# A change to a kernel

A Trainium2 kernel in Tile. Each change is traced through the code before it is run; then its result is given, and at the end why.

## The inputs

From the reference program:

~~~python
D_MODEL = 1024
BATCH = 1
SEQ = 512
DEPTH = 2
CHUNK = 64
N_META = 16
SB_HEADS = 8
SB_HEAD_DIM = 64
SB_WIDTH = SB_HEADS * SB_HEAD_DIM
CONV_CH = D_MODEL // 2
CONV_K = 31
D_FF = 2816
Q_BLOCK = 128
NORM_EPS = 1e-6
LN_EPS = 1e-5
IN_SIZES = [SB_WIDTH, SB_WIDTH, SB_WIDTH, CONV_CH, CONV_CH, D_MODEL, D_MODEL]
IN_SPLITS = [int(s) for s in np.cumsum(IN_SIZES)[:-1]]
IN_WIDTH = int(sum(IN_SIZES))
kernel_name = "hybrid_stickbreak_conformer_macaron"
_drawn_inputs = setup_inputs
def setup_inputs(seed: int = 0) -> dict:
    key = jax.random.key(seed)
    ks = iter(jax.random.split(key, 32))
    def w(shape, fan_in, scale=1.0):
        return jax.random.normal(next(ks), shape, jnp.float32) * (scale * fan_in ** -0.5)
    def gain(shape):
        return 1.0 + 0.05 * jax.random.normal(next(ks), shape, jnp.float32)
    def bias(shape):
        return 0.02 * jax.random.normal(next(ks), shape, jnp.float32)
    L_ = DEPTH
    return {
        "x": jax.random.normal(next(ks), (BATCH, SEQ, D_MODEL), jnp.float32),
        "meta": jax.random.normal(next(ks), (N_META, D_MODEL), jnp.float32),
        "ffn1_norm": gain((L_, D_MODEL)),
        "ffn1_w_gate": w((L_, D_MODEL, D_FF), D_MODEL),
        "ffn1_w_up": w((L_, D_MODEL, D_FF), D_MODEL),
        "ffn1_w_down": w((L_, D_FF, D_MODEL), D_FF),
        "mix_norm": gain((L_, D_MODEL)),
        "w_in": w((L_, D_MODEL, IN_WIDTH), D_MODEL),
        "w_attn_out": w((L_, SB_WIDTH, D_MODEL), SB_WIDTH),
        "conv_w": w((L_, CONV_K, CONV_CH), CONV_K),
        "conv_b": bias((L_, CONV_CH)),
        "conv_ln_g": gain((L_, CONV_CH)),
        "conv_ln_b": bias((L_, CONV_CH)),
        "w_conv_out": w((L_, CONV_CH, D_MODEL), CONV_CH),
        "w_out": w((L_, D_MODEL, D_MODEL), D_MODEL),
        "ffn2_norm": gain((L_, D_MODEL)),
        "ffn2_w_gate": w((L_, D_MODEL, D_FF), D_MODEL),
        "ffn2_w_up": w((L_, D_MODEL, D_FF), D_MODEL),
        "ffn2_w_down": w((L_, D_FF, D_MODEL), D_FF),
        "final_norm": gain((D_MODEL,)),
    }
def setup_inputs(seed=0):
    import zlib
    import numpy as np
    out = dict(_drawn_inputs(seed))
    spreads = {}
    factors = {'conv_b': 3.641, 'conv_ln_b': 6.856}
    for name, (base, spread) in spreads.items():
        noise = np.random.default_rng([zlib.crc32(name.encode()), seed]).standard_normal(out[name].shape)
        drawn = base * np.exp(spread * noise) if base else spread * noise
        out[name] = __import__('jax').numpy.asarray(drawn.astype(out[name].dtype))
    for name, factor in factors.items():
        out[name] = (out[name] * factor).astype(out[name].dtype)
    return out
~~~

## The kernel

This version passes the check below. Parts that the changes do not touch are left out, as marked.

~~~python
from contextlib import ExitStack, contextmanager
import concourse.bass as bass
import concourse.tile as tile
from concourse import mybir
from concourse._compat import with_exitstack
F32 = mybir.dt.float32
F32R = mybir.dt.float32r
BF16 = mybir.dt.bfloat16
AF = mybir.ActivationFunctionType
ALU = mybir.AluOpType
P = 128
D = 1024
SEQ = 512
META = 16
T = SEQ + META
HALF = T // 2
KD = D // P
DEPTH = 2
DFF = 2816
KF = DFF // P
GROUPS = ((0, 4), (4, 10), (10, 16), (16, 22))
PLAIN = 2
ORDER = (0, 4, 1, 5, 2, 6, 3, 7)
CONV = 512
TAPS = 31
PAD = TAPS - 1
LATE = 1000000
EARLY = 3000
CONV_STEP = 4
GS_FILL = ((0,), (1,), (2,3), (4,5, 6, 7))
NEG = -1e30
N_NORM = 3 * DEPTH * KD + KD
C_CONVB = N_NORM
C_LNG = C_CONVB + DEPTH * 4
C_LNB = C_LNG + DEPTH * 4
C_CONVW = C_LNB + DEPTH * 4
N_PAR = C_CONVW + DEPTH * 4 * TAPS
C_ID = 0
C_TRI = 128
C_MASK = 256
C_L4 = 496
C_MS = 752
N_CONST = 784
@with_exitstack
def kernel_body(ctx, tc, hT, par, const, wg1, wu1, wd1, win, wao, wco, wout, wg2, wu2, wd2, out):
    nc = tc.nc
    act, dve, pool, pe = nc.scalar, nc.vector, nc.gpsimd, nc.tensor
    cst = ctx.enter_context(tc.tile_pool(name="cst", bufs=1))
    hpool = ctx.enter_context(tc.tile_pool(name="hpool", bufs=1))
    upool = ctx.enter_context(tc.tile_pool(name="upool", bufs=1))
    wpool = ctx.enter_context(tc.tile_pool(name="wpool", bufs=1))
    npool = ctx.enter_context(tc.tile_pool(name="npool", bufs=1))
    spool = ctx.enter_context(tc.tile_pool(name="spool", bufs=1))
    def f(ap):
        return ap.bitcast(F32)
    def split(x, hi, lo):
        act.copy(hi, x)
        dve.tensor_tensor(out=lo, in0=x, in1=f(hi), op=ALU.subtract)
    @contextmanager
    def priority(offset):
        old = tc.cur_priority
        tc.cur_priority = max(0, old + offset)
        yield
        tc.cur_priority = old
    NOSYNC = mybir.DependencyInfo(mybir.DependencyClass.NoSync, mybir.DependencyReason.DATA)
    SETS = {AF.Ln: "natural_log_exp_and_others", AF.Exp: "natural_log_exp_and_others",
            AF.Silu: "silu_and_others", AF.Sigmoid: "sigmoid_and_others"}
    table = {"set": None, "load": None, "acts": []}
    def fn(out, in_, func, **kw):
        need = SETS[func]
        if table["set"] != need:
            load = act.preload_act_table_set(need)
            for p in table["acts"]:
                tc.add_manual_dep(load.ins, p.ins.name, NOSYNC, reason="table order")
            table.update(set=need, load=load, acts=[])
        i = act.activation(out, in_, func, **kw)
        tc.add_manual_dep(i.ins, table["load"].ins.name, NOSYNC, reason="table order")
        table["acts"].append(i)
    QUAD = ("w11", "s1", "s2", "w21", "s3", "w22", "s4")
    RAW_OF = {"w11": (0, 0), "w22": (1, 1), "w12": (0, 1), "w21": (1, 0)}
    DONE = {"w11": ("w11",), "s1": (), "s2": (), "w21": (), "s3": ("s3",), "w22": ("w22",), "s4": ("s1", "w21")}
    FULL, XO = "full", "x"
    def pv(ps, mode):
        return ps[:, :, :HALF] if mode == FULL else ps[:, 0, :SEQ]
    def sv(t, mode):
        return t[:, :T].rearrange("p (a b) -> p a b", a=2) if mode == FULL else t[:, META:T]
    def ranges(mode):
        return ((0, 0, HALF), (1, HALF, HALF)) if mode == FULL else ((0, META, SEQ),)
    def tri(t, mode):
        return t[:, :T] if mode == FULL else t[:, META:T]
    units = []
    for l in range(DEPTH):
        for fi, (wg, wu, wd) in enumerate(((wg1, wu1, wd1), (wg2, wu2, wd2))):
            if fi == 1:
                for i in range(4):
                    units += [(("b", l, i), win[l, 16 + i], 8), (("a", l, i), win[l, 12 + i], 8)]
                for i in range(4):
                    units += [(("q", l, i), win[l, i], 8), (("k", l, i), win[l, 4 + i], 8), (("v", l, i), win[l, 8 + i], 8)]
                    if i:
                        units += [(("gs", l, j), win[l, 20 + j], 8) for j in GS_FILL[i - 1]]
                units += [(("gs", l, j), win[l, 20 + j], 8) for j in GS_FILL[3]]
                units += [(("ao", l, jj), wao[l, jj], 8) for jj in range(4)]
                units += [(("gc", l, j), win[l, 28 + j], 8) for j in range(8)]
                units += [(("co", l, jj), wco[l, jj], 8) for jj in range(4)]
                units += [(("wo", l, j), wout[l, j], 8) for j in ORDER]
            for m in range(PLAIN):
                units += [((f"g{fi}", l, m), wg[l, m], 8), ((f"u{fi}", l, m), wu[l, m], 8)]
            m = PLAIN
            for gi, (m0, m1) in enumerate(GROUPS):
                while m < m1:
                    units += [((n, fi, l, m), (wg[l], wu[l], m), n) for n in QUAD]
                    m += 2
                units += [((f"d{fi}", l, gi, j), wd[l, j, :, m0:m1], m1 - m0) for j in ORDER]
    LOOK = 3
    RAW = 3
    state = {"prep": 0, "use": 0, "fetch": 0, "out": 0, "sums": 0, "raw": 1}
    ready, raws = {}, {}
    quads = {"pool": None, "of": None}
    def pieces(n, block=None):
        key, src, nk = units[n]
        if nk in QUAD:
            wg, wu, m = src
            k, c = RAW_OF[block or nk]
            return [(4 * e, 4 * e + 4, w[m + c, :, 4 * k:4 * k + 4]) for e, w in enumerate((wg, wu))]
        return [(a, b, src[:, a:b]) for a, b in (((0, 2), (2, nk)) if n == 0 else ((0, nk),))]
    fetches = []
    for n, (key, src, nk) in enumerate(units):
        if nk == "w11":
            fetches += [n, n + 5, n + 3]
        elif nk not in QUAD:
            fetches.append(n)
    def fetch():
        while state["fetch"] < len(fetches) and state["out"] < state["raw"]:
            n = fetches[state["fetch"]]
            state["fetch"] += 1
            state["out"] += 1
            raw = wpool.tile([P, 8, P], F32, tag="wr", bufs=RAW, name="wr")
            for a, b, src in pieces(n):
                nc.sync.dma_start(raw[:, a:b], src)
            raws[units[n][0]] = raw
    def fetch_sums():
        n = state["sums"]
        while n < len(units) and units[n][2] != "w11":
            n += 1
        if n == len(units) or units[n][0][1:3] != quads["of"]:
            return
        state["sums"] = n + 1
        _, *at = units[n][0]
        for name, first in (("s1", "w11"), ("s3", "w22")):
            t = quads["pool"].tile([P, 8, P], F32, tag=name, bufs=2, name=name)
            for a, b, src in pieces(n, first):
                nc.sync.dma_start(t[:, a:b], src)
            for a, b, src in pieces(n, "w12"):
                pool.dma_start(t[:, a:b], src, accum_op=ALU.add)
            raws[(name, *at)] = t
    def prep_unit():
        n = state["prep"]
        key, src, nk = units[n]
        state["prep"] += 1
        fetch()
        hi = wpool.tile([P, 8, P], F32R, tag="wh", bufs=4, name="wh")
        lo = wpool.tile([P, 8, P], F32R, tag="wl", bufs=4, name="wl")
        ready[key] = (hi, lo)
        if nk not in QUAD:
            raw = raws.pop(key)
            for a, b in ((0, 2), (2, nk)) if n == 0 else ((0, nk),):
                split(raw[:, a:b], hi[:, a:b], lo[:, a:b])
            state["out"] -= 1
        else:
            at = key[1:]
            if nk == "w11":
                fetch_sums()
            if nk in ("s2", "s4"):
                x, y = raws[("s1", *at)], raws[("w22" if nk == "s2" else "w21", *at)]
                dve.tensor_tensor(out=x, in0=x, in1=y, op=ALU.add)
            split(raws[("s1" if nk in ("s2", "s4") else nk, *at)], hi, lo)
            for d in DONE[nk]:
                del raws[(d, *at)]
                state["out"] -= d in RAW_OF
        if state["raw"] > 1:
            fetch()
    def unit(*key):
        while state["prep"] < min(len(units), state["use"] + 1 + LOOK):
            if units[state["prep"]][2] in QUAD and quads["pool"] is None:
                break
            prep_unit()
        assert units[state["use"]][0] == key, (units[state["use"]][0], key)
        state["use"] += 1
        return ready.pop(key)
    def gemm(ps, w, k0, nk, xs, mode, a=0, b=None):
        hi, lo = w
        for k in range(a, nk if b is None else b):
            xh, xl = xs[k]
            for pi, (wt, xt) in enumerate(((hi, xh), (hi, xl), (lo, xh))):
                for c, s, n in ranges(mode):
                    pe.matmul(ps[:, c, :n], wt[:, k0 + k, :], xt[:, s:s + n],
                              start=(k == 0 and pi == 0), stop=(k == nk - 1 and pi == 2))
    prm = cst.tile([P, N_PAR], F32, name="prm")
    nc.sync.dma_start(prm, par)
    h = [hpool.tile([P, T], F32, name=f"h{k}") for k in range(KD)]
    for n, k in enumerate(ORDER):
        nc.sync.dma_start(h[k], hT[:, k])
        if n in (0, 3):
            prep_unit()
    state["raw"] = RAW
    neg = cst.tile([P, N_NORM], F32, name="neg")
    dve.tensor_scalar(out=neg, in0=prm[:, :N_NORM], scalar1=-1.0, scalar2=None, op0=ALU.mult)
    cc = cst.tile([P, N_CONST], F32, name="cc")
    nc.sync.dma_start(cc, const)
    ident = cc[:, C_ID:C_ID + P]
    ones = cst.tile([P, P], F32, name="ones")
    pool.memset(ones, 1.0)
    onesm = cst.tile([P, P], F32R, name="onesm")
    dve.tensor_scalar(out=onesm, in0=ones, scalar1=-1.0, scalar2=None, op0=ALU.mult)
    trir = cst.tile([P, P], F32R, name="trir")
    dve.tensor_copy(trir, cc[:, C_TRI:C_TRI + P])
    identb = cst.tile([P, P], BF16, name="identb")
    dve.tensor_copy(identb, ident)
    maskb = cst.tile([P, 240], BF16, name="maskb")
    dve.tensor_copy(maskb, cc[:, C_MASK:C_MASK + 240])
    masksb = cst.tile([64, 32], BF16, name="masksb")
    dve.tensor_copy(masksb, cc[:64, C_MS:C_MS + 32])
    l4 = cc[:64, C_L4:C_L4 + 2 * P]
    bias = cst.tile([P, 4], F32, name="bias")
# ... lines 225 to 228 left out
    B_ONE, B_ZERO = bias[:, 2:3], bias[:, 3:4]
    def col(c):
        return prm[:, c:c + 1]
    def prepare(tp, k, ncol, st, mode=FULL, alloc=None):
        hk = tri(h[k], mode)
        uh = upool.tile([P, T], F32R, tag=f"uh{k}", bufs=1, name=f"uh{k}")
        ul = upool.tile([P, T], F32R, tag=f"ul{k}", bufs=1, name=f"ul{k}")
        act.activation(tri(uh, mode), hk, AF.Copy, scale=col(ncol + k))
        dve.scalar_tensor_tensor(out=tri(ul, mode), in0=hk, scalar=col(ncol + k), in1=f(tri(uh, mode)),
                                 op0=ALU.mult, op1=ALU.subtract)
        st.setdefault("u", {})[k] = (uh, ul)
        squares(tp, k, st, mode)
        st["ncol"] = ncol
        if alloc is not None and 0 <= k - 4 < 3:
            sums(alloc, k - 4, st, mode)
    def squares(tp, k, st, mode):
        hk = tri(h[k], mode)
        sq = tp.tile([P, T], F32, tag="nt", bufs=3, name="sq")
        act.activation(tri(sq, mode), hk, AF.Square)
        n = st["n"] = st.get("n", -1) + 1
        if n == 0:
            st["sq0"] = sq
        else:
            if n == 1:
                st["sum"] = npool.tile([P, T], F32, tag="nsum", bufs=1, name="nsum")
            a = st["sq0"] if n == 1 else st["sum"]
            eng = dve if n >= KD - 2 else pool
            eng.tensor_tensor(out=tri(st["sum"], mode), in0=tri(a, mode), in1=tri(sq, mode), op=ALU.add)
    def halves(mode):
        TH = (T if mode == FULL else SEQ) // 2
        return slice(T - 2 * TH, T - TH), slice(T - TH, T)
    def two(t, mode):
        TH = (T if mode == FULL else SEQ) // 2
        return t[:, :2 * TH].rearrange("p (a b) -> p a b", a=2)
    def stile(kk, name):
        sp, tag, bufs = ((spool, "sa", 8), (spool, "sa", 8), (spool, "sb", 4), (quads["pool"], "sc", 4))[kk]
        return sp.tile([P, T], F32R, tag=tag, bufs=bufs, name=name)
    def sums(alloc, kk, st, mode):
        a, b, ncol = kk, kk + 4, st["ncol"]
        t1, t2 = halves(mode)
        ga, gb, na = col(ncol + a), col(ncol + b), neg[:, ncol + a:ncol + a + 1]
        t, r1, r2 = (two(alloc(), mode) for _ in range(3))
        act.activation(t[:, 1], h[b][:, t2], AF.Copy, scale=gb)
        act.activation(t[:, 0], h[a][:, t2], AF.Copy, scale=ga)
        for o, x, g, y, op in ((r1[:, 0], h[a][:, t2], ga, t[:, 1], ALU.subtract),
                               (r1[:, 1], h[a][:, t1], na, r1[:, 0], ALU.add),
                               (r2[:, 0], h[a][:, t1], ga, t[:, 0], ALU.subtract),
                               (r2[:, 1], h[b][:, t1], gb, r1[:, 1], ALU.add)):
            dve.scalar_tensor_tensor(out=o, in0=x, scalar=g, in1=y, op0=ALU.mult, op1=op)
        parts = []
        for r in (r1, r2):
            hi, lo = (two(stile(kk, n), mode) for n in ("sh", "sl"))
            split(r, hi, lo)
            parts.append((hi, lo))
        st.setdefault("S", {})[kk] = parts
    def rstd_from(tp, src, ps, n, eps, epscol, mode, dst):
        for b, s, w in ranges(mode):
            pe.matmul(ps[:, b, :w], ones, src[:, s:s + w], start=True, stop=True)
        x, y = (tp.tile([P, T], F32, tag="nt", bufs=3, name="nt") for _ in range(2))
        rsqrt(sv(dst, mode), sv(x, mode), sv(y, mode), pv(ps, mode), n, eps, epscol)
    def rsqrt(r, x, y, ps, n, eps, epscol):
        fn(r, ps, AF.Ln, bias=bias[:, epscol:epscol + 1], scale=1.0 / n)
        fn(r, r, AF.Exp, bias=B_ZERO, scale=-0.5)
        dve.tensor_scalar(out=x, in0=ps, scalar1=1.0 / n, scalar2=eps, op0=ALU.mult, op1=ALU.add)
        dve.tensor_tensor(out=y, in0=r, in1=r, op=ALU.mult)
        dve.scalar_tensor_tensor(out=y, in0=y, scalar=-0.5, in1=x, op0=ALU.mult, op1=ALU.mult)
        dve.scalar_tensor_tensor(out=r, in0=y, scalar=1.5, in1=r, op0=ALU.add, op1=ALU.mult)
    def rms_rstd(tp, st, ps, mode):
        dst = npool.tile([P, T], F32, tag="rstd", bufs=1, name="rstd")
        rstd_from(tp, st["sum"], ps, D, 1e-6, 0, mode, dst)
        return dst
    def finish(fp, ptile, w, nk, xs):
        W = SEQ // 2
        st, mode, k = fin, XO, KD - 1
        pn = ptile("pb")
        sq = fp.tile([P, SEQ], F32, tag="nt", bufs=3, name="sq")
        rs = []
        for b in range(2):
            c = slice(META + b * W, META + b * W + W)
            o = slice(b * W, b * W + W)
            pd = ptile()
            hi, lo = w
            for kk in range(nk):
                xh, xl = xs[kk]
                for pi, (wt, xt) in enumerate(((hi, xh), (hi, xl), (lo, xh))):
                    pe.matmul(pd[:, 0, :W], wt[:, kk, :], xt[:, c], start=(kk == 0 and pi == 0),
                              stop=(kk == nk - 1 and pi == 2))
            if b == 0:
                for e in range(2):
                    pe.matmul(pn[:, e, :W], ones, st["sum"][:, META + e * W:META + e * W + W], start=True, stop=False)
            hk = h[k][:, c]
            dve.scalar_tensor_tensor(out=hk, in0=pd[:, 0, :W], scalar=0.5, in1=hk, op0=ALU.mult, op1=ALU.add)
            act.activation(sq[:, o], hk, AF.Square)
            act.activation(fin["hg"][:, k, o], hk, AF.Copy, scale=col(3 * DEPTH * KD + k))
            pe.matmul(pn[:, b, :W], ones, sq[:, o], start=False, stop=True)
            r, x, y = (fp.tile([P, W], F32, tag=f"f{n}", bufs=2, name=f"f{n}") for n in "rxy")
            rsqrt(r, x, y, pn[:, b, :W], D, 1e-6, 0)
            rs.append((o, r))
        for o, r in rs:
            for k0, k1, eng, q in ((0, 3, dve, nc.sync), (3, 6, dve, nc.scalar), (6, 8, pool, nc.sync)):
                t = fin["hg"][:, k0:k1, o]
                eng.tensor_tensor(out=t, in0=t, in1=r.unsqueeze(1).to_broadcast([P, k1 - k0, W]), op=ALU.mult)
                q.dma_start(out[k0:k1, :, o].rearrange("k p t -> p k t"), t)
    fin = {}
    def finish_prepare(fp, k, alloc):
        if not fin:
            fin["hg"] = fp.tile([P, KD, SEQ], F32, tag="hg", bufs=1, name="hg")
        act.activation(fin["hg"][:, k, :], tri(h[k], XO), AF.Copy, scale=col(3 * DEPTH * KD + k))
        squares(fp, k, fin, XO)
    def ffn(l, fi, st, mode, after):
        TH = (T if mode == FULL else SEQ) // 2
        t0 = T - 2 * TH
        toks = halves(mode)
        with tc.tile_pool(name=f"ffn{l}{fi}", bufs=1, reuse_waits="tile") as fp, \
                tc.tile_pool(name=f"psf{l}{fi}", bufs=2, space=bass.MemoryType.PSUM, reuse_waits="tile") as psp:
            a_parts = {}
            norm = {}
            def gtile():
                return fp.tile([P, T], F32, tag="g", bufs=3, name="g")
            first = not st
            if first:
                for k in ORDER:
                    prepare(fp, k, 0, st)
            def ptile(tag="ps"):
                return psp.tile([P, 2, 512], F32, tag=tag, bufs=2 if tag == "ps" else 1, name="p" + tag[-1])
            def parts(u, m):
                if m >= GROUPS[-1][0]:
                    pool.tensor_tensor(out=tri(u, mode), in0=tri(u, mode), in1=tri(norm["r"], mode), op=ALU.mult)
                ah = fp.tile([P, T], F32R, tag="ah", bufs=6, name="ah")
                al = fp.tile([P, T], F32R, tag="al", bufs=6, name="al")
                split(tri(u, mode), tri(ah, mode), tri(al, mode))
                a_parts[m] = (ah, al)
            def plain(tag, key, m):
                ps = ptile(tag)
                hi, lo = unit(f"{key}{fi}", l, m)
                for k in ORDER:
                    xh, xl = st["u"][k]
                    for pi, (wt, xt) in enumerate(((hi, xh), (hi, xl), (lo, xh))):
                        for e, s in enumerate(toks):
                            pe.matmul(ps[:, e, :TH], wt[:, k, :], xt[:, s], start=(k == ORDER[0] and pi == 0),
                                      stop=(k == ORDER[-1] and pi == 2))
                return ps
            def th(t):
                return t[:, t0:T].rearrange("p (a b) -> p a b", a=2)
            def gate_up(m):
                pg = plain("pe" if m else "ps", "g", m)[:, :, :TH]
                if m == 0:
                    norm["r"] = rms_rstd(fp, st, ptile("pb"), mode)
                pu = plain("pb" if m else "ps", "u", m)[:, :, :TH]
                g = gtile()
                u = fp.tile([P, T], F32, tag="up", bufs=3, name="up")
                dve.tensor_tensor(out=th(g), in0=pg, in1=th(norm["r"]), op=ALU.mult)
                fn(tri(g, mode), tri(g, mode), AF.Silu)
                dve.tensor_tensor(out=th(u), in0=pu, in1=th(g), op=ALU.mult)
                parts(u, m)
            late = []
            def quad(sp, m):
                S = st["S"]
                def x(t, k):
                    return [tuple(p[:, toks[t]] for p in st["u"][kk + 4 * k]) for kk in range(KD // 2)]
                def sx(i):
                    return [tuple(p[:, i % 2] for p in S[kk][i // 2]) for kk in range(KD // 2)]
                def products(ps, name, xs, start=False):
                    hi, lo = unit(name, fi, l, m)
                    for e in range(2):
                        for kk, (xh, xl) in enumerate(xs):
                            for pi, (wt, xt) in enumerate(((hi, xh), (hi, xl), (lo, xh))):
                                pe.matmul(ps[:, e, :TH], wt[:, 4 * e + kk, :], xt, start=start and kk == 0 and pi == 0,
                                          stop=kk == 3 and pi == 2, skip_group_check=True)
                def v(t):
                    return t[:, :, :TH]
                g = [gtile() for _ in range(2)]
                u = [fp.tile([P, T], F32, tag="up", bufs=3, name="up") for _ in range(2)]
                def out(c, n, t):
                    s = toks[t]
                    dve.tensor_tensor(out=g[n][:, s], in0=c[:, 0, :TH], in1=norm["r"][:, s], op=ALU.mult)
                    fn(g[n][:, s], g[n][:, s], AF.Silu)
                    dve.tensor_tensor(out=u[n][:, s], in0=c[:, 1, :TH], in1=g[n][:, s], op=ALU.mult)
                A = ptile()
                products(A, "w11", x(0, 0), True)
                B = ptile("pb")
                act.copy(v(B), v(A))
                G = ptile()
                products(G, "s1", sx(0), True)
                q = sp.tile([P, 2, TH], F32, tag="q", bufs=2, name="q")
                act.copy(q, v(G))
                while late:
                    parts(*late.pop())
                products(B, "s2", sx(1))
                E = ptile("pe")
                dve.scalar_tensor_tensor(out=v(E), in0=v(B), scalar=-1.0, in1=q, op0=ALU.mult, op1=ALU.add)
                products(A, "w21", x(0, 1))
                out(A, 0, 0)
                products(B, "s3", sx(2))
                c22 = sp.tile([P, 2, TH], F32, tag="c22", bufs=2, name="c22")
                dve.scalar_tensor_tensor(out=c22, in0=v(B), scalar=-1.0, in1=q, op0=ALU.mult, op1=ALU.add)
                products(E, "w22", sx(3))
                out(c22, 1, 1)
                out(E, 1, 0)
                parts(u[1], m + 1)
                products(B, "s4", x(1, 1))
                out(B, 0, 1)
                late.append((u[0], m))
            def down(gi, tp=None):
                while late:
                    parts(*late.pop())
                m0, m1 = GROUPS[gi]
                last = gi == len(GROUPS) - 1
                xs = [a_parts[m] for m in range(m0, m1)]
                nk = m1 - m0
                tags = ("ps", "ps", "pb", "pe")
                def update(j, pd):
                    if last:
                        dve.scalar_tensor_tensor(out=sv(h[j], mode), in0=pv(pd, mode), scalar=0.5, in1=sv(h[j], mode),
                                                 op0=ALU.mult, op1=ALU.add)
                        after(tp, j, gtile)
                        return
                    t = fp.tile([P, T], F32, tag="nt", bufs=3, name="dt")
                    dve.scalar_tensor_tensor(out=sv(t, mode), in0=pv(pd, mode), scalar=0.5, in1=sv(norm["r"], mode),
                                             op0=ALU.mult, op1=ALU.mult)
                    pool.tensor_tensor(out=tri(h[j], mode), in0=tri(h[j], mode), in1=tri(t, mode), op=ALU.add)
                ws = [unit(f"d{fi}", l, gi, j) for j in ORDER[:2]]
                pds = [ptile() for j in range(2)]
                for k0, k1 in ((0, nk - 2), (nk - 2, nk)):
                    for j in range(2):
                        gemm(pds[j], ws[j], 0, nk, xs, mode, k0, k1)
                for n in range(2):
                    update(ORDER[n], pds[n])
                for n, j in list(enumerate(ORDER))[2:]:
                    if last and after is finish_prepare and j == KD - 1:
                        finish(tp, ptile, unit(f"d{fi}", l, gi, j), nk, xs)
                        break
                    pd = ptile(tags[n % 4])
                    gemm(pd, unit(f"d{fi}", l, gi, j), 0, nk, xs, mode)
                    update(j, pd)
            with tc.tile_pool(name=f"quad{l}{fi}", bufs=1, reuse_waits="tile") as sp:
                quads.update(pool=sp, of=(fi, l))
                fetch_sums()
                for m in range(PLAIN):
                    if m == 0:
                        for kk in range(0 if first else 3, 4):
                            sums(gtile, kk, st, mode)
                    gate_up(m)
                m = PLAIN
                for gi, (m0, m1) in enumerate(GROUPS):
                    while m < m1:
                        quad(sp, m)
                        m += 2
                    if gi < len(GROUPS) - 1:
                        down(gi)
                quads["pool"] = None
            with tc.tile_pool(name=f"tail{l}{fi}", bufs=1, reuse_waits="tile") as tp:
                down(len(GROUPS) - 1, tp)
    PIECES = ((3, 272, 256, 0), (2, 256, 272, 112), (1, 128, 400, 112), (0, 16, 512, 128))
    def mixer(l, st, omode, after):
        last = omode == XO
        with ExitStack() as es:
            bp = es.enter_context(tc.tile_pool(name=f"mix{l}", bufs=1, reuse_waits="tile"))
# ... lines 487 to 489 left out
            def gemm_b(psp, w, k0, nk, xs, mode):
                hi, lo = w
                if psp is None:
                    z = ztile()
                    outs = [(z[:, b, :n], slice(s, s + n)) for b, s, n in ranges(mode)]
                else:
                    outs = [(psp.tile([P, 512], F32, tag="ps", name="ps")[:, :s.stop - s.start], s) for s in halves[mode]]
                for n, k in enumerate(ORDER if xs is u else range(nk)):
                    xh, xl = xs[k]
                    for pi, (wt, xt) in enumerate(((hi, xh), (hi, xl), (lo, xh))):
                        for ps, s in outs:
                            pe.matmul(ps, wt[:, k0 + k, :], xt[:, s], start=(n == 0 and pi == 0),
                                      stop=(n == nk - 1 and pi == 2))
                return outs
            def times(dst, outs, other, d0=0, taps=CONV_STEP):
                for ps, s in outs:
                    i = dve.tensor_tensor(out=dst[:, d0 + s.start:d0 + s.stop], in0=ps, in1=other[:, s], op=ALU.mult)
                last_evac[0] = i
                conv_some(taps, i)
# ... lines 509 to 511 left out
            def conv_some(n, behind):
                with priority(LATE):
                    while n and todo and todo[0][0] < len(uc):
                        i, k = todo.pop(0)
                        w0 = C_CONVW + (l * 4 + i) * TAPS
                        if k == 0:
                            ylist.append(bp.tile([P, PAD + T], F32, tag="cv", bufs=5, name=f"y{i}"))
# ... lines 519 to 525 left out
                        tc.add_manual_dep(t.ins, behind.ins.name, NOSYNC, reason="convolution in the gaps")
                        n -= 1
            def project(psp, *key, mode=FULL):
                return gemm_b(psp, unit(*key), 0, KD, u, mode)
            with tc.tile_pool(name=f"psm{l}", bufs=3, space=bass.MemoryType.PSUM, reuse_waits="tile") as psp, \
                    tc.tile_pool(name=f"psz{l}", bufs=2, space=bass.MemoryType.PSUM, reuse_waits="tile") as psz:
                def ztile():
                    return psz.tile([P, 2, 512], F32, tag="z", name="z")
                with tc.tile_pool(name=f"glu{l}", bufs=1, reuse_waits="tile") as glu:
                    for i in range(4):
                        outs = project(None, "b", l, i)
                        if i == 0:
                            rs["r"] = npool.tile([P, T], F32, tag="rstd", bufs=1, name="rstd")
                            rstd_from(glu, st["sum"], ztile(), D, 1e-6, 0, FULL, rs["r"])
                        t = glu.tile([P, T], F32, tag="tmp", bufs=3, name="tmp")
                        times(t, outs, rs["r"])
                        fn(t, t, AF.Sigmoid)
                        c = bp.tile([P, PAD + T], F32, tag="cv", bufs=5, name=f"uc{i}")
# ... lines 544 to 548 left out
                def gate_sb(j):
                    g = spool.tile([P, T], F32, tag="sa", bufs=8, name=f"gs{j}")
                    times(g, project(psp, "gs", l, j, mode=omode), rs["r"])
                    gates.append(g)
                o_parts = []
                with tc.tile_pool(name=f"att{l}", bufs=1, reuse_waits="tile") as ap_:
                    def qkv(i):
                        ts = []
                        for nm, s, mode in (("q", 0.125, omode), ("k", 1.0, FULL), ("v", 1.0, FULL)):
                            t = spool.tile([P, T], F32, tag="sb", bufs=4, name=nm + "f")
                            for ps, c in project(psp, nm, l, i, mode=mode):
                                ev = dve.scalar_tensor_tensor(out=t[:, c], in0=ps, scalar=s, in1=rs["r"][:, c],
                                                              op0=ALU.mult, op1=ALU.mult)
                            conv_some(CONV_STEP, ev)
                            ts.append(t)
                        return ts
                    def softplus(dst, z, np_):
                        act.activation(dst, z, AF.Abs)
                        fn(dst, dst, AF.Exp, bias=bias[:np_, 3:4], scale=-1.0)
                        fn(dst, dst, AF.Ln, bias=bias[:np_, 2:3], scale=1.0)
                        dve.scalar_tensor_tensor(out=dst, in0=z, scalar=0.0, in1=dst, op0=ALU.max, op1=ALU.add)
                    def attend(i, qf, kf, vf):
                        QS, KH, KL = [], [], []
                        qc = META if last else 0
                        for hh in range(2):
                            r = slice(64 * hh, 64 * hh + 64)
                            o = slice(64 - 64 * hh, 128 - 64 * hh)
                            qs = ap_.tile([P, T], F32R, tag=f"qs{hh}", bufs=1, name="qs")
                            kh = ap_.tile([P, SEQ], F32R, tag=f"kh{hh}", bufs=1, name="kh")
                            kl = ap_.tile([P, SEQ], F32R, tag=f"kl{hh}", bufs=1, name="kl")
# ... lines 579 to 596 left out
                        e4 = ap_.tile([64, 32], F32, tag="e4", bufs=2, name="e4")
                        a4 = ap_.tile([64, 32], F32, tag="a4", bufs=2, name="a4")
# ... lines 599 to 602 left out
                        corner = ap_.tile([P, 2, 16], F32, tag="corner", bufs=2, name="corner")
                        zc = zs[96:128, 0:64].rearrange("p (a b) -> p a b", a=2)[:, :, :16]
                        dve.tensor_copy(corner[96:128], zc)
                        pt = psp.tile([P, 512], F32, tag="ps", name="pt")
                        for t in range(4):
                            pe.transpose(pt[:, t * P:(t + 1) * P], vf[:, t * P:(t + 1) * P], ident)
                        v = ap_.tile([P, 4, P], F32, tag="v", bufs=2, name="v")
                        dve.tensor_copy(v.rearrange("p t c -> p (t c)"), pt)
                        vb = ap_.tile([64, 2, P], F32, tag="vb", bufs=2, name="vb")
                        pool.memset(vb, 0.0)
                        pt = psp.tile([P, 512], F32, tag="ps", name="pt2")
# ... lines 614 to 619 left out
                        oh = bp.tile([P, T], F32R, tag=f"oh{i}", bufs=1, name="oh")
                        ol = bp.tile([P, T], F32R, tag=f"ol{i}", bufs=1, name="ol")
# ... lines 622 to 625 left out
                        po = psz.tile([P, 512], F32, tag="o", bufs=1, name="po")
                        pe.matmul(po[:, 496:512], vb[:, 0, :], a4[:, :16], start=True, stop=False, skip_group_check=True)
                        later = []
                        for t, q0, n, m0 in PIECES:
# ... lines 630 to 639 left out
                            sp = ap_.tile([P, 2, 512], F32, tag="big", bufs=4, name="sp")[:, :, :n]
                            sh, sl = (ap_.tile([P, 2, n], F32R, tag=f"s{x}{t}" if t else "big", bufs=1 if t else 4,
# ... lines 642 to 655 left out
                            a = ap_.tile([P, 2, 512], F32, tag="big", bufs=4, name="a")[:, :, :n]
# ... lines 657 to 672 left out
            with tc.tile_pool(name=f"post{l}", bufs=1, reuse_waits="tile") as pp, \
                    tc.tile_pool(name=f"psq{l}", bufs=6, space=bass.MemoryType.PSUM, reuse_waits="tile") as psp:
# ... lines 675 to 682 left out
                def gtile():
                    return pp.tile([P, T], F32, tag="gc", bufs=4, name="gc")
                def gate_conv(js):
                    for j in js:
                        g = gtile() if j >= 4 else spool.tile([P, T], F32, tag="sb", bufs=4, name="gc")
                        times(g, gemm_b(psp, unit("gc", l, j), 0, KD, u, omode), rs["r"])
                        gcs.append(g)
                def chan_sum(ts):
                    s = npool.tile([P, T], F32, tag="nsum", bufs=1, name="lsum")
                    pool.tensor_tensor(out=tri(s, omode), in0=tri(ts[0], omode), in1=tri(ts[1], omode), op=ALU.add)
                    for t in ts[2:]:
                        pool.tensor_tensor(out=tri(s, omode), in0=tri(s, omode), in1=tri(t, omode), op=ALU.add)
                    return s
# ... lines 696 to 698 left out
                ps = psp.tile([P, 2, 512], F32, tag="ln", bufs=1, name="ps_ln")
# ... lines 700 to 702 left out
                for i in range(4):
                    dve.scalar_tensor_tensor(out=sv(ylist[i], omode), in0=pv(ps, omode), scalar=-1.0 / CONV,
                                             in1=sv(ylist[i], omode), op0=ALU.mult, op1=ALU.add)
                    q = pp.tile([P, T], F32, tag="nt", bufs=3, name="lsq")
# ... lines 707 to 710 left out
                ps = psp.tile([P, 2, 512], F32, tag="ln", bufs=1, name="ps_ln")
                lr = pp.tile([P, T], F32, tag="lr", bufs=1, name="lr")
                rstd_from(pp, s, ps, CONV, 1e-5, 1, omode, lr)
                yc = []
                for i in range(4):
                    y = tri(ylist[i], omode)
                    dve.tensor_tensor(out=y, in0=y, in1=tri(lr, omode), op=ALU.mult)
                    sg = tri(pp.tile([P, T], F32, tag="nt", bufs=3, name="sg"), omode)
# ... lines 719 to 722 left out
                    yh = pp.tile([P, T], F32R, tag=f"yh{i}", bufs=1, name="yh")
                    yl = pp.tile([P, T], F32R, tag=f"yl{i}", bufs=1, name="yl")
# ... lines 725 to 730 left out
                for jj in range(4):
                    w = unit("co", l, jj)
                    for e in range(2):
# ... lines 734 to 739 left out
                        mh = mp.tile([P, T], F32R, tag=f"{mt}h{j}", bufs=1, name="mh")
                        ml = mp.tile([P, T], F32R, tag=f"{mt}l{j}", bufs=1, name="ml")
# ... lines 742 to 747 left out
    st = {}
# ... lines 749 to 759 left out
        st = st3
def kernel(**inputs):
# ... lines 762 to 765 left out
    def tiles(w, group=1):
        L, K, N = w.shape
        kt, nt = K // P, N // P
        w = w.reshape(L, kt, P, nt // group, group, P).transpose(0, 3, 2, 4, 1, 5)
        return np.ascontiguousarray(w.reshape(L, nt // group, P, group * kt, P))
    def chan(v):
        return v.reshape(-1, P).T
    hT = np.concatenate([a["meta"], a["x"][0]], axis=0).T.reshape(KD, P, T).transpose(1, 0, 2)
    norms = np.stack([a["ffn1_norm"], a["mix_norm"], a["ffn2_norm"]], axis=1)
    cw = a["conv_w"].reshape(DEPTH, TAPS, 4, P).transpose(3, 0, 2, 1).reshape(P, -1)
    par = np.concatenate([chan(norms), chan(a["final_norm"]), chan(a["conv_b"]), chan(a["conv_ln_g"]),
                          chan(a["conv_ln_b"]), cw], axis=1)
# ... lines 778 to 784 left out
    for e in range(2):
# ... lines 786 to 788 left out
        const[r, C_MS:C_MS + 32] = np.tile(const[:16, C_MASK + 112:C_MASK + 128], (1, 2))
# ... lines 790 to 798 left out
    for k in list(arrays):
        arrays[k] = np.ascontiguousarray(arrays[k])
        args.append(nc.dram_tensor(k, arrays[k].shape, F32, kind="ExternalInput").ap())
    args.append(nc.dram_tensor("outT", (KD, P, SEQ), F32, kind="ExternalOutput").ap())
# ... lines 803 to 808 left out
~~~

## The check

Each version is built for the chip and then run in the instruction-level simulator with its race detector on. The run must end, and the outputs must be finite and agree with the reference within bounds. A version can fail by a data race, a semaphore race, a deadlock, NaN or inf, wrong values, a read of memory that it has not written, or a refusal by the build. The simulator fills memory that was never written with NaN and refuses most reads of bytes that still belong to an earlier tile. Tile gives a tile its slot at its first write; tiles of one tag take their slots in the order in which the code first writes them, while other ready work may be reordered; a deadlock over slots is found when the kernel is built.

## Change 1, to the kernel above

~~~diff
--- before.py
+++ after.py
@@ -21,6 +21,7 @@
 GROUPS = ((0, 4), (4, 10), (10, 16), (16, 22))
 PLAIN = 2
 ORDER = (0, 4, 1, 5, 2, 6, 3, 7)
+BEGIN = ((0, 1), (1, 2), (2, 4), (4, 6), (6, 8))
 CONV = 512
 TAPS = 31
 PAD = TAPS - 1
@@ -113,7 +114,7 @@
                 units += [((f"d{fi}", l, gi, j), wd[l, j, :, m0:m1], m1 - m0) for j in ORDER]
     LOOK = 3
     RAW = 3
-    state = {"prep": 0, "use": 0, "fetch": 0, "out": 0, "sums": 0, "raw": 1}
+    state = {"prep": 0, "use": 0, "fetch": 0, "out": 0, "sums": 0}
     ready, raws = {}, {}
     quads = {"pool": None, "of": None}
     def pieces(n, block=None):
@@ -122,7 +123,7 @@
             wg, wu, m = src
             k, c = RAW_OF[block or nk]
             return [(4 * e, 4 * e + 4, w[m + c, :, 4 * k:4 * k + 4]) for e, w in enumerate((wg, wu))]
-        return [(a, b, src[:, a:b]) for a, b in (((0, 2), (2, nk)) if n == 0 else ((0, nk),))]
+        return [(0, nk, src[:, :nk])]
     fetches = []
     for n, (key, src, nk) in enumerate(units):
         if nk == "w11":
@@ -130,7 +131,7 @@
         elif nk not in QUAD:
             fetches.append(n)
     def fetch():
-        while state["fetch"] < len(fetches) and state["out"] < state["raw"]:
+        while state["fetch"] < len(fetches) and state["out"] < RAW:
             n = fetches[state["fetch"]]
             state["fetch"] += 1
             state["out"] += 1
@@ -163,8 +164,7 @@
         ready[key] = (hi, lo)
         if nk not in QUAD:
             raw = raws.pop(key)
-            for a, b in ((0, 2), (2, nk)) if n == 0 else ((0, nk),):
-                split(raw[:, a:b], hi[:, a:b], lo[:, a:b])
+            split(raw[:, :nk], hi[:, :nk], lo[:, :nk])
             state["out"] -= 1
         else:
             at = key[1:]
@@ -177,8 +177,7 @@
             for d in DONE[nk]:
                 del raws[(d, *at)]
                 state["out"] -= d in RAW_OF
-        if state["raw"] > 1:
-            fetch()
+        fetch()
     def unit(*key):
         while state["prep"] < min(len(units), state["use"] + 1 + LOOK):
             if units[state["prep"]][2] in QUAD and quads["pool"] is None:
@@ -196,13 +195,16 @@
                     pe.matmul(ps[:, c, :n], wt[:, k0 + k, :], xt[:, s:s + n],
                               start=(k == 0 and pi == 0), stop=(k == nk - 1 and pi == 2))
     prm = cst.tile([P, N_PAR], F32, name="prm")
-    nc.sync.dma_start(prm, par)
+    nc.scalar.dma_start(prm[:, :N_NORM], par[:, :N_NORM])
     h = [hpool.tile([P, T], F32, name=f"h{k}") for k in range(KD)]
-    for n, k in enumerate(ORDER):
-        nc.sync.dma_start(h[k], hT[:, k])
-        if n in (0, 3):
-            prep_unit()
-    state["raw"] = RAW
+    begin = [wpool.tile([P, 8, P], F32, tag="wr", bufs=RAW, name="wr") for _ in range(3)]
+    for a, b in BEGIN:
+        for k in range(a, b):
+            nc.sync.dma_start(h[k], hT[:, k])
+        for raw, (_, src, _) in zip(begin, units):
+            nc.sync.dma_start(raw[:, a:b], src[:, a:b])
+    state.update(prep=3, use=3, fetch=3)
+    nc.sync.dma_start(prm[:, N_NORM:], par[:, N_NORM:])
     neg = cst.tile([P, N_NORM], F32, name="neg")
     dve.tensor_scalar(out=neg, in0=prm[:, :N_NORM], scalar1=-1.0, scalar2=None, op0=ALU.mult)
     cc = cst.tile([P, N_CONST], F32, name="cc")
@@ -263,24 +265,29 @@
     def stile(kk, name):
         sp, tag, bufs = ((spool, "sa", 8), (spool, "sa", 8), (spool, "sb", 4), (quads["pool"], "sc", 4))[kk]
         return sp.tile([P, T], F32R, tag=tag, bufs=bufs, name=name)
-    def sums(alloc, kk, st, mode):
+    def sums(alloc, kk, st, mode, which=(0, 1)):
         a, b, ncol = kk, kk + 4, st["ncol"]
         t1, t2 = halves(mode)
         ga, gb, na = col(ncol + a), col(ncol + b), neg[:, ncol + a:ncol + a + 1]
-        t, r1, r2 = (two(alloc(), mode) for _ in range(3))
-        act.activation(t[:, 1], h[b][:, t2], AF.Copy, scale=gb)
-        act.activation(t[:, 0], h[a][:, t2], AF.Copy, scale=ga)
-        for o, x, g, y, op in ((r1[:, 0], h[a][:, t2], ga, t[:, 1], ALU.subtract),
-                               (r1[:, 1], h[a][:, t1], na, r1[:, 0], ALU.add),
-                               (r2[:, 0], h[a][:, t1], ga, t[:, 0], ALU.subtract),
-                               (r2[:, 1], h[b][:, t1], gb, r1[:, 1], ALU.add)):
-            dve.scalar_tensor_tensor(out=o, in0=x, scalar=g, in1=y, op0=ALU.mult, op1=op)
-        parts = []
-        for r in (r1, r2):
+        S = st.setdefault("S", {}).setdefault(kk, {})
+        for i in which:
+            t, r = (two(alloc(), mode) for _ in range(2))
+            if i == 0:
+                act.activation(t[:, 0], h[b][:, t2], AF.Copy, scale=gb)
+                rows = ((h[a][:, t2], ga, t[:, 0], ALU.subtract), (h[a][:, t1], na, r[:, 0], ALU.add))
+            else:
+                act.activation(t[:, 0], h[a][:, t2], AF.Copy, scale=ga)
+                act.activation(t[:, 1], h[b][:, t1], AF.Copy, scale=gb)
+                rows = ((h[a][:, t1], ga, t[:, 0], ALU.subtract),)
+            for n, (x, g, y, op) in enumerate(rows):
+                dve.scalar_tensor_tensor(out=r[:, n], in0=x, scalar=g, in1=y, op0=ALU.mult, op1=op)
             hi, lo = (two(stile(kk, n), mode) for n in ("sh", "sl"))
+            if i == 0:
+                S["r"] = r
+            else:
+                dve.tensor_tensor(out=r[:, 1], in0=t[:, 1], in1=S.pop("r")[:, 1], op=ALU.add)
             split(r, hi, lo)
-            parts.append((hi, lo))
-        st.setdefault("S", {})[kk] = parts
+            S[i] = (hi, lo)
     def rstd_from(tp, src, ps, n, eps, epscol, mode, dst):
         for b, s, w in ranges(mode):
             pe.matmul(ps[:, b, :w], ones, src[:, s:s + w], start=True, stop=True)
@@ -346,9 +353,6 @@
             def gtile():
                 return fp.tile([P, T], F32, tag="g", bufs=3, name="g")
             first = not st
-            if first:
-                for k in ORDER:
-                    prepare(fp, k, 0, st)
             def ptile(tag="ps"):
                 return psp.tile([P, 2, 512], F32, tag=tag, bufs=2 if tag == "ps" else 1, name="p" + tag[-1])
             def parts(u, m):
@@ -370,19 +374,47 @@
                 return ps
             def th(t):
                 return t[:, t0:T].rearrange("p (a b) -> p a b", a=2)
-            def gate_up(m):
-                pg = plain("pe" if m else "ps", "g", m)[:, :, :TH]
-                if m == 0:
-                    norm["r"] = rms_rstd(fp, st, ptile("pb"), mode)
-                pu = plain("pb" if m else "ps", "u", m)[:, :, :TH]
+            def evac(m, pg, pu):
                 g = gtile()
                 u = fp.tile([P, T], F32, tag="up", bufs=3, name="up")
                 dve.tensor_tensor(out=th(g), in0=pg, in1=th(norm["r"]), op=ALU.mult)
                 fn(tri(g, mode), tri(g, mode), AF.Silu)
                 dve.tensor_tensor(out=th(u), in0=pu, in1=th(g), op=ALU.mult)
                 parts(u, m)
+            def head():
+                pg = plain("ps", "g", 0)
+                norm["r"] = rms_rstd(fp, st, ptile("pe"), mode)
+                sums(gtile, 3, st, mode)
+                evac(0, pg[:, :, :TH], plain("ps", "u", 0)[:, :, :TH])
+                pg = plain("pb", "g", 1)
+                evac(1, pg[:, :, :TH], plain("pe", "u", 1)[:, :, :TH])
+            def first_head():
+                ws = [tuple(wpool.tile([P, 8, P], F32R, tag=n, bufs=4, name=n) for n in ("wh", "wl")) for _ in begin]
+                pss = [ptile(t) for t in ("ps", "ps", "pb")]
+                for a, b in BEGIN:
+                    for k in range(a, b):
+                        prepare(fp, k, 0, st)
+                    for raw, (hi, lo) in zip(begin, ws):
+                        split(raw[:, a:b], hi[:, a:b], lo[:, a:b])
+                    for k in range(a, b):
+                        xh, xl = st["u"][k]
+                        for ps, (hi, lo) in zip(pss, ws):
+                            for pi, (wt, xt) in enumerate(((hi, xh), (hi, xl), (lo, xh))):
+                                for e, s in enumerate(toks):
+                                    pe.matmul(ps[:, e, :TH], wt[:, k, :], xt[:, s], start=(k == 0 and pi == 0),
+                                              stop=(k == KD - 1 and pi == 2))
+                norm["r"] = rms_rstd(fp, st, ptile("pe"), mode)
+                g = fp.tile([P, T], F32, tag="up", bufs=3, name="up")
+                act.copy(th(g), pss[2][:, :, :TH])
+                for kk in range(KD // 2):
+                    sums(gtile, kk, st, mode, (0,))
+                evac(0, pss[0][:, :, :TH], pss[1][:, :, :TH])
+                evac(1, th(g), plain("pb", "u", 1)[:, :, :TH])
+            def rest():
+                for kk in range(KD // 2):
+                    sums(gtile, kk, st, mode, (1,))
             late = []
-            def quad(sp, m):
+            def quad(sp, m, between=None):
                 S = st["S"]
                 def x(t, k):
                     return [tuple(p[:, toks[t]] for p in st["u"][kk + 4 * k]) for kk in range(KD // 2)]
@@ -415,6 +447,8 @@
                 while late:
                     parts(*late.pop())
                 products(B, "s2", sx(1))
+                if between:
+                    between()
                 E = ptile("pe")
                 dve.scalar_tensor_tensor(out=v(E), in0=v(B), scalar=-1.0, in1=q, op0=ALU.mult, op1=ALU.add)
                 products(A, "w21", x(0, 1))
@@ -464,15 +498,11 @@
             with tc.tile_pool(name=f"quad{l}{fi}", bufs=1, reuse_waits="tile") as sp:
                 quads.update(pool=sp, of=(fi, l))
                 fetch_sums()
-                for m in range(PLAIN):
-                    if m == 0:
-                        for kk in range(0 if first else 3, 4):
-                            sums(gtile, kk, st, mode)
-                    gate_up(m)
+                (first_head if first else head)()
                 m = PLAIN
                 for gi, (m0, m1) in enumerate(GROUPS):
                     while m < m1:
-                        quad(sp, m)
+                        quad(sp, m, rest if first and m == PLAIN else None)
                         m += 2
                     if gi < len(GROUPS) - 1:
                         down(gi)
~~~

### Trace

1. The hunks, in order.
- `BEGIN` is added: five k-ranges covering 0..7.
- `state` loses `"raw"`; `pieces` returns one piece; `fetch` bounds on `RAW` = 3; `prep_unit` splits once and always calls `fetch()`. Tags `wr`, `wh`, `wl`.
- `prm` is loaded in two DMAs (scalar queue, then sync). `h[k]` and three `begin` tiles (tag `wr`) are loaded interleaved, and `prep`, `use`, `fetch` are set to 3.
- `sums` gains `which`. Each half allocates `t, r`, and half 0 leaves `S["r"] = r` for half 1. Tags: that of `alloc`, plus `sa`, `sb`, `sc`.
- The up-front `prepare` loop goes from `ffn`.
- `gate_up` becomes `evac`, `head`, `first_head`, `rest`. PSUM tags `ps`, `pb`, `pe`; SBUF tags `g`, `up`, `wh`, `wl`.
- `quad` takes `between`, called after the "s2" products; the driver passes `rest` for the first quad of the first FFN.

2. Unit bookkeeping. The first units are g0/0, u0/0, g0/1, u0/1, then the quad. Three are loaded by `zip(begin, units)` and the counters start at 3. `plain("pb", "u", 1)` calls `unit("u0", l, 1)`, and `units[3]` has key `("u0", 0, 1)`, so the assert holds.
`prep` then runs until min(len, 3+1+3) = 7: u1, w11, s1, s2. In the first of these, `fetch()` takes u1, w11 and w22 (`out` = 3). After u1's split `out` drops to 2 and w21 is fetched. s2 needs `raws[("s1",..)]`, placed by the earlier `fetch_sums()`, and `raws[("w22",..)]`, already fetched. Closed.

3. Are `begin` tiles overwritten too early? `wr` has 3 slots and `begin` takes 3. The next `wr` tile is written in `fetch()`, called from `unit` after all `split(raw[:, a:b], ...)` of `first_head`. Releases depend on those splits, which wait on nothing later. Tags `wh`/`wl` have 4 slots: three for `ws`, one for u1; w11's waits for the matmuls on `ws`, all written earlier. Closed.

4. Parameter reads. `col(ncol + k)` and `neg` read columns below `N_NORM`, written by the scalar-queue DMA. Later columns come from the sync DMA. Both are tracked writes on one tile, and together they cover all of `N_PAR`. Closed.

5. PSUM in `first_head`. `ptile` tags give `ps` 2 slots, `pb` 1, `pe` 1, each tile two banks: eight banks. `pss` uses ps, ps, pb and the norm uses pe. The second `pb` (u1) follows `act.copy(th(g), pss[2]...)`, the last read of the first. Each accumulation has start at `k == 0 and pi == 0` for each e, in its own bank, and stop at k = 7. The Trainium skill's PSUM page says `first_mm` clears the has_written bits of the whole bank in the quadrants written. Halves e = 0 and 1 lie in different banks, so neither clears the other. Closed.

6. Norm squares: `squares` runs for k = 0..7 in order. sq0 is used at n = 1, and tag `nt` has 3 slots: sq0, the second sq, then rotation. The `n >= KD - 2` choice of engine is legal in SBUF. Closed.

7. Arithmetic of `sums`. Half 0: r[:,0] = ga·h[a]t2 − gb·h[b]t2, then r[:,1] = −ga·h[a]t1 + r[:,0]. Half 1: r2[:,0] = ga·h[a]t1 − ga·h[a]t2, and r2[:,1] = gb·h[b]t1 + r1[:,1]. These are the old formulas. `quad` reads `S[kk][i // 2]` with i//2 in {0, 1}, which are dict keys now. Values are unchanged.

8. Lifetime of `r` with `which=(0, 1)`. `t` and `r` of half 0 take two slots of `g`, `t` and `r` of half 1 two more. The first `t` is dead once r[:,0] is written. So live at once: r(half 0), t(half 1), r(half 1), which is 3. `g` has `bufs=3`, so `head()`'s `sums(gtile, 3, st, mode)` fits.

9. Lifetime of `r` in `first_head`: `for kk in range(KD // 2): sums(gtile, kk, st, mode, (0,))`. Each call stores `S["r"] = r`. Its last reader is in `rest()`, `in1=S.pop("r")[:, 1]`, inside the first quad. How many `g` slots stay held?
- kk = 0: t0 in slot 0, r0 in slot 1. t0 is released after r0[:,0]. r0 stays held for `rest`.
- kk = 1: t1 in a free slot, say 2; r1 in slot 0. t1 is released. r0 and r1 stay held.
- kk = 2: t2 in slot 2. r2 is first written by the `scalar_tensor_tensor` whose in1 is `t[:, 0]`, that is t2, so t2 must be live at that write. Slots 0, 1, 2 hold r1, r0, t2. No slot is free for r2.

10. Can a slot open? t2's only reader is the write of r2[:,0], which is the blocked instruction. r0's remaining reader is the `tensor_tensor` in `rest` for kk = 0, half 1. Its operands need `t` and `r` tiles of half 1, which are also `g` tiles and come later in code order than r2. Tiles of one tag get their first write in code order, so those cannot be written before r2. r1 is held likewise. Hence r2 waits on r0 or r1 or t2, and each of them waits on r2.

11. Could the `g` name in `first_head` refer to other storage? `alloc` is `gtile`, `fp.tile([P, T], F32, tag="g", bufs=3, name="g")`, in one pool, with no larger `bufs` elsewhere in `ffn`. The local `g` in `first_head` uses tag `up` and does not help. Is the later read real? `two(...)` is a view of the same tile, and `r[:, 1]` was written in half 0, so the read keeps the tile alive. Four `r` tiles would need holding at once, plus working ones, and `evac` also wants a `g` tile before `rest`.

12. Remaining places. The `sa` tag holds 8 tiles for kk 0 and 1, `sb` 4 and `sc` 4, which suits four (hi, lo) pairs. `up` in `first_head` holds the saved g and the two u tiles: 3. `between()` runs after `products(B, "s2", sx(1))`, which needs only `S[kk][0]`, and before "s3", which needs `S[kk][1]`. No further fault is seen there.

13. Weighing. Only one fault was found: the hold of `r0`, `r1` and `t2` over a 3-slot `g` tag closes a cycle at kk = 2 of `first_head`. It depends on no timing and is met when slots are assigned during the build. No illegal operand, unwritten read or wrong value precedes it. The forecast is a deadlock over slots, reported at build time.

Verdict before the run: it deadlocks (chance of passing: 3 in 100).

### Result

The version deadlocked.

~~~text
DeadlockException: Deadlock detected!
Tile g_423 (needed by I-425, InstTensorScalarPtr from kernel.py::283) is waiting for a slot of tag 'g' (without tag= or offset=, a tile's tag is its name) of pool 'ffn00' (bufs=3); all of that tag's slots are held by g_405, g_414, g_422.
Tile s1_1005 (needed by I-1006, InstDMACopy from kernel.py::153) is waiting for a slot of tag 's1' (without tag= or offset=, a tile's tag is its name) of pool 'quad00' (bufs=2); all of that tag's slots are held by s1_140, s1_468.
Tile s3_1010 (needed by I-1011, InstDMACopy from kernel.py::153) is waiting for a slot of tag 's3' (without tag= or offset=, a tile's tag is its name) of pool 'quad00' (bufs=2); all of that tag's slots are held by s3_145, s3_473.
Tile ps_552 (needed by I-557, InstMatmult from kernel.py::428) is waiting for a slot of tag 'ps' (without tag= or offset=, a tile's tag is its name) of pool 'psf00' (bufs=2); all of that tag's slots are held by ps_156, ps_157.
Tile wh_584 (needed by I-586, InstTensorCopy from kernel.py::58) is waiting for a slot of tag 'wh' (without tag= or offset=, a tile's tag is its name) of pool 'wpool' (bufs=4); all of that tag's slots are held by wh_466, wh_482, wh_486, wh_553.
Tile wr_691 (needed by I-692, InstDMACopy from kernel.py::140) is waiting for a slot of tag 'wr' (without tag= or offset=, a tile's tag is its name) of pool 'wpool' (bufs=3); all of that tag's slots are held by wr_456, wr_480, wr_618.
If the tiles on a line above must be live at the same time, raise bufs= for their tag or give some of them another tag.
  line 833, in kernel: with tile.TileContext(nc) as tc:
~~~

## Trying a fix

Steps 9 and 10 already found this fault. In the message, `g_423`, needed by I-425, is r2; `g_405`, `g_414` and `g_422` are r0, r1 and t2, filling `bufs=3`. The waits on `s1`, `s3`, `ps`, `wh` and `wr` lie behind it. Half 1 must stop reading half 0's tile.

~~~diff
--- before.py
+++ after.py
@@ -275,16 +275,13 @@
             if i == 0:
                 act.activation(t[:, 0], h[b][:, t2], AF.Copy, scale=gb)
-                rows = ((h[a][:, t2], ga, t[:, 0], ALU.subtract), (h[a][:, t1], na, r[:, 0], ALU.add))
+                rows = ((0, h[a][:, t2], ga, t[:, 0], ALU.subtract), (1, h[a][:, t1], na, r[:, 0], ALU.add))
             else:
                 act.activation(t[:, 0], h[a][:, t2], AF.Copy, scale=ga)
-                act.activation(t[:, 1], h[b][:, t1], AF.Copy, scale=gb)
-                rows = ((h[a][:, t1], ga, t[:, 0], ALU.subtract),)
-            for n, (x, g, y, op) in enumerate(rows):
+                act.activation(t[:, 1], h[b][:, t2], AF.Copy, scale=gb)
+                rows = ((0, h[a][:, t1], ga, t[:, 0], ALU.subtract), (1, h[a][:, t2], ga, t[:, 1], ALU.subtract),
+                        (1, h[a][:, t1], na, r[:, 1], ALU.add), (1, h[b][:, t1], gb, r[:, 1], ALU.add))
+            for n, x, g, y, op in rows:
                 dve.scalar_tensor_tensor(out=r[:, n], in0=x, scalar=g, in1=y, op0=ALU.mult, op1=op)
             hi, lo = (two(stile(kk, n), mode) for n in ("sh", "sl"))
-            if i == 0:
-                S["r"] = r
-            else:
-                dve.tensor_tensor(out=r[:, 1], in0=t[:, 1], in1=S.pop("r")[:, 1], op=ALU.add)
             split(r, hi, lo)
             S[i] = (hi, lo)
~~~

Half 1 now rebuilds the missing sum from `h`, which no `down` has changed before `rest`, with the operations of the passing kernel. Each half needs one `t` and one `r`, both free after its own split, so three `g` slots suffice. No tile or tag grows, and half 1 gains vector work. The remaining risk is a second slot cycle hidden behind this one; the `wh`, `wr`, `up` and PSUM counts all close when recounted. Chance of passing: 87 in 100.

The patched version passed the check.

The run confirms that the build finishes and the check passes; the patched version was not run on a chip. The patch cures the fault: no `g` tile is kept for a later call. It gives up the shared sum, so half 1 issues four vector operations before its split instead of two, also in calls that run both halves together. "Half 1 must stop reading half 0's tile" is too strong: a larger `bufs` or a separate tag could also break the cycle.

## Why change 1 failed

The rule that decides the case stands in the check's text: a tile takes its slot at its first write, and tiles of one tag are first written in code order. A tile kept for a reader that itself needs later tiles of that tag therefore cannot free its slot until those tiles have got theirs; here the slots ran out first. In the passing kernel, `t`, `r1` and `r2` were three tiles consumed inside one `sums` call.

On a chip. The build stops while the instructions are being ordered, so no program exists and nothing reaches a chip.

The trace in hindsight. Step 9 decided it, with step 10 closing the cycle. Step 8 correctly finds that `head()` fits in three slots, since there both halves run in one call.

Step 12 is false where it says the tags suit "four (hi, lo) pairs". Four kk values times two halves give eight pairs, 16 tiles: `sa` 8, `sb` 4, `sc` 4. The capacity still fits.

The patched version leaves the bookkeeping of units, the `wr`, `wh` and PSUM slots as change 1 set them, and it builds and passes. That bears out steps 2, 3 and 5: the other waits in the message did not form a cycle of their own.

To carry over. When one helper call is split into two passes and a tile is kept from the first pass for the second, count, at each point up to the first release in the second pass, the tiles kept so far plus the working tiles of that tag live there, and compare the largest count with `bufs`. In change 1 that count reaches six: four kept `r` tiles, and the `t` and `r` of the first half 1.
